# A change to a kernel

A Trainium2 kernel in Tile. Each change is traced through the code before it is run; then its result is given, and at the end why.

## The inputs

From the reference program:

~~~python
D_MODEL = 1024
BATCH = 1
SEQ = 512
DEPTH = 2
CHUNK = 64
Q_BLOCK = 128
N_HEADS = 4
HEAD_DIM = 128
BRANCH_W = N_HEADS * HEAD_DIM
RET_DK = HEAD_DIM
RET_DV = HEAD_DIM
GLA_DK = HEAD_DIM // 2
GLA_DV = HEAD_DIM
GLA_LOWRANK = 16
GLA_TAU = 16.0
FOX_D = HEAD_DIM
N_BRANCH = 3
D_FF = 2816
CONV_W = 3
ROPE_BASE = 10000.0
EPS = 1e-6
IN_SPLITS = (
    N_HEADS * RET_DK, N_HEADS * RET_DK, N_HEADS * RET_DV, N_HEADS * RET_DV,
    N_HEADS * GLA_DK, N_HEADS * GLA_DK, N_HEADS * GLA_DV, GLA_LOWRANK, N_HEADS * GLA_DV,
    N_HEADS * FOX_D, N_HEADS * FOX_D, N_HEADS * FOX_D, N_HEADS,
)
IN_W = sum(IN_SPLITS)
kernel_name = 'hybrid_ret_gla_fox_adaln_convffn'
F32 = jnp.float32
_drawn_inputs = setup_inputs
def setup_inputs(seed: int = 0) -> dict:
    key = jax.random.key(seed)
    ks = jax.random.split(key, 24)
    def nrm(k, shape, scale):
        return jax.random.normal(k, shape, F32) * scale
    L, D = DEPTH, D_MODEL
    return {
        'x': nrm(ks[0], (BATCH, SEQ, D), 1.0),
        'c': nrm(ks[1], (BATCH, D), 1.0),
        'norm1_g': 1.0 + nrm(ks[2], (L, D), 0.02),
        'norm2_g': 1.0 + nrm(ks[3], (L, D), 0.02),
        'w_ada': nrm(ks[4], (L, D, 6 * D), 0.5 * D ** -0.5),
        'b_ada': nrm(ks[5], (L, 6 * D), 0.02),
        'w_in': nrm(ks[6], (L, D, IN_W), D ** -0.5),
        'w_gla_a2': nrm(ks[7], (L, GLA_LOWRANK, N_HEADS * GLA_DK), GLA_LOWRANK ** -0.5),
        'b_gla_a': nrm(ks[8], (L, N_HEADS * GLA_DK), 0.1),
        'b_fox_f': 1.0 + nrm(ks[9], (L, N_HEADS), 0.1),
        'ret_norm_g': 1.0 + nrm(ks[10], (L, N_HEADS * RET_DV), 0.02),
        'gla_norm_g': 1.0 + nrm(ks[11], (L, GLA_DV), 0.02),
        'q_norm_g': 1.0 + nrm(ks[12], (L, FOX_D), 0.02),
        'k_norm_g': 1.0 + nrm(ks[13], (L, FOX_D), 0.02),
        'w_br': nrm(ks[14], (L, N_BRANCH, BRANCH_W, D), BRANCH_W ** -0.5),
        'w_mg': nrm(ks[15], (L, D, N_BRANCH * D), D ** -0.5),
        'b_mg': nrm(ks[16], (L, N_BRANCH * D), 0.02),
        'w_o': nrm(ks[17], (L, D, D), D ** -0.5),
        'w_up': nrm(ks[18], (L, D, 2 * D_FF), D ** -0.5),
        'w_conv': nrm(ks[19], (L, CONV_W, D_FF), CONV_W ** -0.5),
        'b_conv': nrm(ks[20], (L, D_FF), 0.02),
        'w_down': nrm(ks[21], (L, D_FF, D), D_FF ** -0.5),
    }
def setup_inputs(seed=0):
    import zlib
    import numpy as np
    out = dict(_drawn_inputs(seed))
    spreads = {}
    factors = {'norm1_g': 5.813,
     'norm2_g': 6.748,
     'b_gla_a': 7.698,
     'b_fox_f': 8.0,
     'ret_norm_g': 8.0,
     'gla_norm_g': 8.0,
     'q_norm_g': 8.0,
     'k_norm_g': 8.0,
     'b_mg': 8.0,
     'b_conv': 8.0}
    for name, (base, spread) in spreads.items():
        noise = np.random.default_rng([zlib.crc32(name.encode()), seed]).standard_normal(out[name].shape)
        drawn = base * np.exp(spread * noise) if base else spread * noise
        out[name] = jnp.asarray(drawn.astype(out[name].dtype))
    for name, factor in factors.items():
        out[name] = (out[name] * factor).astype(out[name].dtype)
    return out
~~~

## The kernel

This version passes the check below. Parts that the changes do not touch are left out, as marked.

~~~python
from contextlib import ExitStack
import concourse.bass as bass
import concourse.tile as tile
from concourse import mybir
from concourse._compat import with_exitstack
F32 = mybir.dt.float32
F32R = mybir.dt.float32r
BF16 = mybir.dt.bfloat16
AF = mybir.ActivationFunctionType
ALU = mybir.AluOpType
AX = mybir.AxisListType
E_ = ("e", 0)
P0 = ("p", 0)
P1 = ("p", 1)
P2 = ("p", 2)
L = 2
W0, W1, W2 = 10, 5, 10
K0, K1 = 2, 5
GB0 = 8
S0, S1, S2, S3 = 5, 2, 10, 8
NA = 3
D = 1024
S = 512
NH = 4
HD = 128
DFF = 2816
KD = D // 128
KFF = DFF // 128
NB = S // 128
EPS = 1e-6
GKW = 276
UW = 1024
PC = {}
# ... lines 34 to 37 left out
    _o += _w
NP = _o
CC = {}
_o = 0
for _n, _w in (("ident", 128), ("suf", 128), ("mask", 128), ("ind", 2),
               ("eps", 1), ("heps", 1), ("one", 1), ("mhalf", 1)):
    CC[_n] = (_o, _w)
    _o += _w
NC = _o
H0 = slice(0, S // 2)
H1 = slice(S // 2, S)
def _plan():
    v, w = [], [0]
    def plain(n):
        for _ in range(n):
            v.append(("r", w[0], None))
            w[0] += 1
    def pair():
        b = w[0]
        a11, a21, a12, a22 = ((b + 2 * i, b + 2 * i + 1) for i in range(4))
        for dst, src in ((a11, None), (a21, a22), (a12, None), (a21, a11), (a11, a21), (a21, a12), (a22, None)):
            for i in range(2):
                v.append(("r", dst[i], None if src is None else src[i]))
        w[0] += 8
    for _ in range(L):
        plain(8 + 3 + 2)
        pair()
        pair()
        plain(12 + 36 + 8 + 6 + 2 * (KFF - 3) + KFF)
    lim, m = [0], 0
    for t in v:
        m = max(m, t[1] + 1)
        lim.append(m)
    return v, lim
@with_exitstack
def tile_hybrid_layers(ctx: ExitStack, tc: tile.TileContext, xT, cvec, wall, wada, par, a2, cst, tabs, out):
    nc = tc.nc
    PS = bass.MemoryType.PSUM
    const = ctx.enter_context(tc.tile_pool(name="const", bufs=1))
    slots = ctx.enter_context(tc.tile_pool(name="slots", bufs=NSLOT))
    wr_p = ctx.enter_context(tc.tile_pool(name="wr", bufs=6))
    wh_p = ctx.enter_context(tc.tile_pool(name="wh", bufs=5))
    wl_p = ctx.enter_context(tc.tile_pool(name="wl", bufs=5))
    sm_p = ctx.enter_context(tc.tile_pool(name="sm", bufs=2))
    dr_p = ctx.enter_context(tc.tile_pool(name="dr", bufs=2, space=bass.MemoryType.DRAM))
    psm = ctx.enter_context(tc.tile_pool(name="psm", bufs=8 - NA, space=PS))
    psa = ctx.enter_context(tc.tile_pool(name="psa", bufs=NA, space=PS))
    V, A, G, T, Q = nc.vector, nc.scalar, nc.gpsimd, nc.tensor, nc.sync
    def slot(nm, dt=F32):
        return slots.tile([128, S], dt, tag="slot", name=nm)
    def bm(nm="bm"):
        return psm.tile([128, S], F32, tag="m", name=nm)
    live = [0]
    def free(n=1):
        live[0] -= n
    def ba(nm="ba"):
        live[0] += 1
        return psa.tile([128, S], F32, tag="a", name=nm)
    C = const.tile([128, NC], F32, tag="cst", name="cst")
    def cc(n):
        o, w = CC[n]
        return C[:, o:o + w]
    P_l = [const.tile([128, NP], F32, tag=f"par{l}", name=f"par{l}") for l in range(L)]
    def pp(l, n, i=0, w=1):
        o, _ = PC[n]
        return P_l[l][:, o + i:o + i + w]
    mod = [const.tile([128, 48], F32, tag=f"mod{l}", name=f"mod{l}") for l in range(L)]
    der = [const.tile([128, 32], F32, tag=f"der{l}", name=f"der{l}") for l in range(L)]
    a2t = [const.tile([21, 256], F32, tag=f"a2{l}", name=f"a2{l}") for l in range(L)]
    cact = const.tile([128, D], F32, tag="cact", name="cact")
    ones = const.tile([128, 128], F32, tag="ones", name="ones")
    onesr = const.tile([128, 128], F32R, tag="onesr", name="onesr")
    warm = const.tile([128, S], BF16, tag="warm", name="warm")
# ... lines 111 to 114 left out
    NU = len(plan)
    def dbg(*a):
        if DBG:
            print(*a, tickcount[0], "unit", cur[0])
    endv, accs, last = {}, [], {}
    for i, t in enumerate(plan):
        if t[2] is not None:
            accs.append((i, t[1], t[2], last.get(t[1], -1)))
        endv[t[1]] = last[t[1]] = i
    def dma_to(u, soft=False):
        while state["dma"] < wlim[min(u, NU)]:
            i = state["dma"]
            if soft and sum(endv[k] >= state["lo"] for k in range(i)) >= 6:
                return
            raw[i] = wr_p.tile([128, UW], F32, tag="wr", name="wr")
            Q.dma_start(out=raw[i], in_=wall[i])
            state["dma"] += 1
    def acc_to(u):
        while accs and accs[0][0] < u and accs[0][3] < state["lo"] and accs[0][1] in raw:
            _, dst, src, _ = accs.pop(0)
            G.dma_start(out=raw[dst], in_=wall[src], accum_op=ALU.add)
    def prep_hi(u):
        while state["prep"] < min(u, NU):
            i = state["prep"]
            dma_to(i + 1)
            acc_to(i + 1)
            hi = wh_p.tile([128, UW], F32R, tag="wh", name="wh")
            A.copy(hi, raw[plan[i][1]])
            wgt[i] = (hi, None)
            state["prep"] += 1
    def prep_lo(u):
        while state["lo"] < min(u, NU):
            i = state["lo"]
            hi = wgt[i][0]
            lo = wl_p.tile([128, UW], F32R, tag="wl", name="wl")
            V.tensor_tensor(lo, raw[plan[i][1]], hi.bitcast(F32), op=ALU.subtract)
            wgt[i] = (hi, lo)
            state["lo"] += 1
            acc_to(i + 6)
    def prep_to(u):
        prep_hi(u)
        prep_lo(u)
# ... lines 157 to 159 left out
    def ada_dma():
        if ada_jobs and not ada_raw:
            l, b, post = ada_jobs.pop(0)
            r = wr_p.tile([128, D], F32, tag="wr", name="ar")
            Q.dma_start(out=r, in_=wada[l * 48 + b])
            ada_raw.append((l, b, post, r))
    def ada_sum(l, b, r):
        V.scalar_tensor_tensor(out=r, in0=r, scalar=1.0, in1=cact, op0=ALU.mult, op1=ALU.mult,
                               accum_out=mod[l][:, b:b + 1])
    def ada_step():
        if ada_raw:
            l, b, post, r = ada_raw.pop(0)
            ada_sum(l, b, r)
            if post:
                post()
        ada_dma()
    def ada_need(l, sec):
        while any(j[:2] <= (l, sec * 8 + 7) for j in ada_raw + ada_jobs):
            ada_step()
    def ada_fin(l, sec, k0, k1):
        m = mod[l][:, sec * 8 + k0:sec * 8 + k1]
        b = pp(l, "bada", sec * 8 + k0, k1 - k0)
        if sec in (1, 4):
            V.scalar_tensor_tensor(out=m, in0=m, scalar=1.0, in1=b, op0=ALU.add, op1=ALU.add)
            V.tensor_tensor(m, m, pp(l, "g1" if sec == 1 else "g2", k0, k1 - k0), op=ALU.mult)
        else:
            V.tensor_tensor(m, m, b, op=ALU.add)
    for l in range(L):
        for sec in ((0, 1, 2, 3, 4, 5) if l else (2, 3, 4, 5)):
            for b in range(8):
                ada_jobs.append((l, sec * 8 + b, (lambda l=l, sec=sec: ada_fin(l, sec, 0, 8)) if b == 7 else None))
    def setup_layer(l):
        Q.dma_start(out=P_l[l], in_=par[l])
        Q.dma_start(out=a2t[l], in_=a2[l])
    def derive(l):
        d = der[l]
        V.tensor_scalar(d[:, 0:24], pp(l, "bmg", 0, 24), 0.5, None, op0=ALU.mult)
        V.tensor_scalar(d[:, 24:28], pp(l, "retg", 0, 4), 0.5, None, op0=ALU.mult)
        V.tensor_scalar(d[:, 28:29], pp(l, "glag"), 0.5, None, op0=ALU.mult)
        V.tensor_scalar(d[:, 29:30], pp(l, "qg"), float(HD) ** -0.5, None, op0=ALU.mult)
    pend = []
    active = []
    queue = []
    def flush():
        while pend:
            pend.pop(0)()
    def advance(kind):
        for g in list(active):
# ... lines 208 to 216 left out
            if g[1] is None:
                active.remove(g)
    def tick(n=1, fl=True):
        for g in active:
            g[2] = False
        if cool[0] > 0:
            cool[0] -= 1
        if queue and len(active) < 8 and cool[0] == 0:
            it, cool[0] = queue.pop(0)
            active.append([it, next(it), False])
        advance("e")
        if fl:
            flush()
        advance("p")
        if ada_on[0] and tickcount[0] % 2 == 1:
            ada_step()
        tickcount[0] += 1
        if DBG:
            print("T", tickcount[0], len(active), len(queue), live[0], cur[0], [g[0].__name__ for g in active])
    tickcount = [0]
    cool = [0]
    ada_on = [True]
    def drain():
        flush()
        while active or queue:
            tick(1)
    def mm3(o, wh, wl, ah, al, first, last):
        T.matmul(o, lhsT=wh, rhs=ah, start=first, stop=False)
        T.matmul(o, lhsT=wh, rhs=al, start=False, stop=False)
        T.matmul(o, lhsT=wl, rhs=ah, start=False, stop=last)
    cur = [0]
    depth = [3]
    far = [1]
    def ahead():
        prep_to(cur[0] + depth[0])
        dma_to(cur[0] + depth[0] + far[0], far[0] > 1)
    def unit():
        u = cur[0]
        prep_to(u + 1)
        cur[0] += 1
        return wgt.pop(u)
    def col_block(act, evac, half=True, ticks=1):
        ahead()
        wh, wl = unit()
        o = bm()
        for kc in range(KD):
            sl = slice(kc * 128, kc * 128 + 128)
            mm3(o, wh[:, sl], wl[:, sl], act[kc][0], act[kc][1], kc == 0, kc == KD - 1)
            if kc == 3:
                tick(ticks)
        pend.append(lambda: evac(o))
        tick(ticks, False)
    HS = (slice(0, S // 2), slice(S // 2, S))
    FULL = slice(0, S)
    def square_acc(k, acc, ts=FULL):
        if k == 0:
            A.activation(acc[:, ts], x[k][:, ts], AF.Square)
        else:
            t = slot("sq")
            A.activation(t[:, ts], x[k][:, ts], AF.Square)
            V.tensor_tensor(acc[:, ts], acc[:, ts], t[:, ts], op=ALU.add)
    class Norm:
        def __init__(self, acc):
            self.acc = acc
            self.ps = bm("nrm")
            self.pb = bm("nrmb")
            self.rb = slot("rb")
            self.v = sm_p.tile([128, 4], F32, tag="v", name="v")
            self.r = sm_p.tile([128, 4], F32, tag="r", name="r")
        def sums(self, b0, b1):
            for b in range(b0, b1):
                T.matmul(self.ps[:, b:b + 1], lhsT=self.acc[:, b * 128:b * 128 + 128], rhs=ones[:, 0:1],
                         start=True, stop=True)
            v, r = self.v[:, b0:b1], self.r[:, b0:b1]
            V.tensor_scalar(v, self.ps[:, b0:b1], 1.0 / D, EPS, op0=ALU.mult, op1=ALU.add)
            G.tensor_tensor(r, v, cc("mhalf").to_broadcast([128, b1 - b0]), op=ALU.pow)
        def spread(self, b0, b1, copy=True):
            for b in range(b0, b1):
                T.matmul(self.pb[:, b * 128:b * 128 + 128], lhsT=self.r[:, b:b + 1].to_broadcast([128, 128]),
                         rhs=cc("ident"), start=True, stop=True)
            if copy:
                self.copy(b0, b1)
        def copy(self, b0, b1):
            ts = slice(b0 * 128, b1 * 128)
            A.copy(self.rb[:, ts], self.pb[:, ts])
    def h_alloc():
        return [(slot("hhi", F32R), slot("hlo", F32R)) for _ in range(KD)]
    tks = {}
    xs = {}
    def h_a(l, sec, k, rb, h, ts):
        Acol = mod[l][:, (sec + 1) * 8 + k:(sec + 1) * 8 + k + 1]
        Bcol = mod[l][:, sec * 8 + k:sec * 8 + k + 1]
        t = tks.get((l, k)) if sec == 0 else None
        if t is None:
            t = slot("ht")
        if sec == 0:
            tks[l, k] = t
        V.scalar_tensor_tensor(out=t[:, ts], in0=x[k][:, ts], scalar=Acol, in1=rb[:, ts], op0=ALU.mult, op1=ALU.mult)
        A.activation(h[k][0][:, ts], t[:, ts], AF.Identity, bias=Bcol)
        return t
    def h_b(l, sec, k, t, h, ts):
        Bcol = mod[l][:, sec * 8 + k:sec * 8 + k + 1]
        V.scalar_tensor_tensor(out=h[k][1][:, ts], in0=t[:, ts], scalar=Bcol, in1=h[k][0][:, ts].bitcast(F32),
                               op0=ALU.add, op1=ALU.subtract)
    def ada0_load(k):
        for i in (1, 0):
            for q in range(2):
                ada0[k, i, q] = slot("ad")
                Q.dma_start(out=ada0[k, i, q], in_=wada[i * 8 + k, :, q * S:q * S + S])
    def ada0_part(kc, i):
        part = sm_p.tile([128, 2], F32, tag="part", bufs=4, name="part")
        for q in range(2):
            r = ada0[kc, i, q]
            V.scalar_tensor_tensor(out=r, in0=r, scalar=1.0, in1=cact[:, q * S:q * S + S], op0=ALU.mult,
                                   op1=ALU.mult, accum_out=part[:, q:q + 1])
        return part
    def ada0_fin(kc, i, part, E):
        m = mod[0][:, i * 8 + kc:i * 8 + kc + 1]
        E.tensor_tensor(m, part[:, 0:1], part[:, 1:2], op=ALU.add)
        E.tensor_tensor(m, m, pp(0, "bada", i * 8 + kc), op=ALU.add)
        if i:
            E.tensor_scalar(m, m, 1.0, None, op0=ALU.add)
            E.tensor_tensor(m, m, pp(0, "g1", kc), op=ALU.mult)
    def ada0_sum(kc, i, E=G):
        ada0_fin(kc, i, ada0_part(kc, i), E)
    def head_group(l, sec, nm, h, half):
        live[0] += NA
        GB = GB0 if not half else 6
        depth[0] = 1
        banks = [psa.tile([128, S], F32, tag="a", name="ga") for _ in range(NA)] + [bm() for _ in range(GB - NA)]
        got = {}
        def mms(kc, hf, bs=range(GB)):
            ts = FULL if hf is None else HS[hf]
            fl = [kc * GB + b for b in bs]
            for f in fl:
                if f // 8 not in got:
                    got[f // 8] = unit()
            for n, (wi, hi) in enumerate(((0, 0), (1, 0), (0, 1))):
                for f in fl:
                    T.matmul(banks[f % GB][:, ts], lhsT=got[f // 8][wi][:, (f % 8) * 128:(f % 8) * 128 + 128],
                                 rhs=h[kc][hi][:, ts], start=kc == 0 and hf != 1 and n == 0,
                                 stop=kc == KD - 1 and n == 2, skip_group_check=hf is not None)
# ... lines 359 to 387 left out
            def hc(n=1):
                for _ in range(n):
                    if hq:
                        kc, hf = hq.pop(0)
                        hp.append((kc, hf, h_a(l, sec, kc, nm.rb, h, HS[hf])))
                    if hp and (len(hp) > 1 or not hq):
                        kc, hf, t = hp.pop(0)
                        h_b(l, sec, kc, t, h, HS[hf])
# ... lines 396 to 415 left out
    def tail_blocks(js, n, wof, act, upd, sq, acc, nxt):
# ... lines 417 to 421 left out
        for hf in (0, 1):
            for j in js:
                for kc in range(n):
                    def f(hf=hf, j=j, kc=kc):
                        wh, wl = wof(j, kc)
                        mm3(os[j, hf][:, HS[hf]], wh, wl, act[kc][0][:, HS[hf]], act[kc][1][:, HS[hf]], kc == 0, kc == n - 1)
                        if kc == n - 1:
                            upd(j, os[j, hf], HS[hf])
                            sq(j, acc, HS[hf])
                    todo[hf].append(f)
        for f in todo[0]:
            f()
        t = todo[1]
        nm = Norm(acc)
        for i, f in enumerate(t):
            f()
            if i == S0:
# ... lines 439 to 447 left out
        return nm
    def split(src, nm, scale=None):
        hi = slot(nm + "h", F32R)
        lo = slot(nm + "l", F32R)
        if scale is None:
            A.copy(hi, src)
            V.tensor_tensor(lo, src, hi.bitcast(F32), op=ALU.subtract)
        else:
            A.activation(hi, src, AF.Copy, scale=scale)
            V.scalar_tensor_tensor(out=lo, in0=src, scalar=scale, in1=hi.bitcast(F32), op0=ALU.mult, op1=ALU.subtract)
        return hi, lo
    def layer(l, nm, h):
        R = {}
        def qk_norm(i):
# ... lines 462 to 472 left out
            y, t, v = slot("qy"), sq, slot("qv")
            A.activation(y, ps, AF.Ln, bias=cc("eps"), scale=1.0 / HD)
            A.activation(v, ps, AF.Identity, bias=cc("heps"), scale=-0.5 / HD)
            A.activation(y, y, AF.Exp, scale=-0.5)
            A.activation(t, y, AF.Square)
            G.tensor_tensor(t, t, v, op=ALU.mult)
            yield E_
            free()
            V.scalar_tensor_tensor(out=y, in0=t, scalar=1.5, in1=y, op0=ALU.add, op1=ALU.mult)
            g = der[l][:, 29:30] if i < 4 else pp(l, "kg")
            V.scalar_tensor_tensor(out=raw_t, in0=raw_t, scalar=g, in1=y, op0=ALU.mult, op1=ALU.mult)
            R["qn", i] = True
# ... lines 485 to 489 left out
        def qk_evac(i):
            def f(o):
                R["qk", i] = slot("qk")
                if i % 2:
                    A.copy(R["qk", i], o)
                else:
                    V.tensor_copy(R["qk", i], o)
                queue.append((qk_norm(i), 2))
            return f
        A.preload_act_table_set("natural_log_exp_and_others")
        for i, o in enumerate(banks):
            qk_evac(i)(o)
        cool[0] = 8
        ahead()
        free(NA)
        tabd = sm_p.tile([128, 8], F32, tag="tabd", name="tabd")
        V.tensor_tensor(tabd[:, 0:4], mod[l][:, 4:8], mod[l][:, 0:4], op=ALU.subtract)
        V.tensor_scalar(tabd[:, 4:8], mod[l][:, 4:8], -1.0, None, op0=ALU.mult)
        tt = {}
        tmid = {}
        def t_sum(k):
            ta, tb = slot("ta"), slot("tb")
            c, d = tks.pop((l, k)), tks.pop((l, k + 4))
            V.tensor_tensor(ta[:, H0], c[:, H0], c[:, H1], op=ALU.subtract)
            V.scalar_tensor_tensor(out=ta[:, H1], in0=d[:, H1], scalar=-1.0, in1=ta[:, H0], op0=ALU.mult,
# ... lines 515 to 520 left out
            A.copy(ah[:, H0], ta[:, H0])
            A.activation(ah[:, H1], ta[:, H1], AF.Identity, bias=tabd[:, 4 + k:5 + k])
            A.copy(bh, tb)
            tmid[k] = ta, tb, ah, bh
        def t_low(k):
            ta, tb, ah, bh = tmid.pop(k)
            al, bl = slot("tal", F32R), slot("tbl", F32R)
            V.tensor_tensor(al[:, H0], ta[:, H0], ah[:, H0].bitcast(F32), op=ALU.subtract)
            V.scalar_tensor_tensor(out=al[:, H1], in0=ta[:, H1], scalar=tabd[:, 4 + k:5 + k],
                                   in1=ah[:, H1].bitcast(F32), op0=ALU.add, op1=ALU.subtract)
            V.tensor_tensor(bl, tb, bh.bitcast(F32), op=ALU.subtract)
            tt[k, 1], tt[k, 2] = (ah, al, 0), (ah, al, 256)
            tt[k, 3], tt[k, 4] = (bh, bl, 0), (bh, bl, 256)
        def pair_group(done):
            flush()
            while live[0] > NA - 1:
                tick()
            q = {}
            for k in range(4):
                q[k, 11], q[k, 12] = (*h[k], 0), (*h[k], 256)
                q[k, 21], q[k, 22] = (*h[k + 4], 0), (*h[k + 4], 256)
            bA, bB = [bm(), bm()], [bm(), bm()]
            o11, o12, o21, o22 = ([slot("pr"), slot("pr")] for _ in range(4))
            def prod(banks, key, first, evac):
                us = []
                for t in range(2):
                    flush()
                    prep_lo(cur[0] + 3 - t)
                    prep_hi(cur[0] + 4 - t)
                    dma_to(cur[0] + 10, True)
                    if not t:
                        us = [unit(), unit()]
                    for k in range(4):
                        ah, al, o = q[k, key] if key > 4 else tt[k, key]
                        ts = slice(o + t * 128, o + t * 128 + 128)
                        wh, wl = us[k // 2]
                        ws = slice((k % 2) * S, (k % 2) * S + S)
                        T.matmul(banks[t], lhsT=ah[:, ts], rhs=wh[:, ws], start=first and k == 0, stop=False,
                                 skip_group_check=True)
                        T.matmul(banks[t], lhsT=ah[:, ts], rhs=wl[:, ws], start=False, stop=False,
                                 skip_group_check=True)
                        T.matmul(banks[t], lhsT=al[:, ts], rhs=wh[:, ws], start=False, stop=k == 3,
                                 skip_group_check=True)
                        if k == 1 and not t:
                            tick()
                    pend.append(lambda t=t: evac(t))
            prod(bA, 11, True, lambda t: A.copy(o11[t], bA[t]))
            prod(bB, 1, True, lambda t: A.copy(o22[t], bB[t]))
            while live[0] > NA - 1:
                tick()
            bC = [bm(), ba()]
            def e11(t):
                V.tensor_tensor(o11[t], o11[t], bC[t], op=ALU.add)
                if t:
                    free()
            prod(bC, 21, True, e11)
            prod(bA, 2, False, lambda t: A.copy(o12[t], bA[t]))
            prod(bA, 3, False, lambda t: V.scalar_tensor_tensor(out=o22[t], in0=bA[t], scalar=-1.0, in1=o22[t],
                                                                op0=ALU.mult, op1=ALU.subtract))
            prod(bB, 22, False, lambda t: V.tensor_tensor(o12[t], o12[t], bB[t], op=ALU.add))
            def e21(t):
                A.activation(o21[t], bA[t], AF.Copy, scale=-1.0)
                if t:
                    done(o11 + o12, o21 + o22)
            prod(bA, 4, False, e21)
        TS = [lambda: t_sum(0), lambda: (t_sum(1), t_low(0)), lambda: (t_sum(2), t_low(1)),
              lambda: (t_sum(3), t_low(2)), lambda: t_low(3)]
        def tok_group(nunits, kper, width, evac, extra):
            flush()
            os = [bm() for _ in range(NB)]
            k = 0
            for _ in range(nunits):
                ahead()
                extra.pop(0)()
                wh, wl = unit()
                for kk in range(min(kper, KD - k)):
                    ws = slice(kk * width, kk * width + width)
                    for b in range(NB):
                        bs = slice(b * 128, b * 128 + 128)
                        o = os[b][:, 0:width]
# ... lines 601 to 604 left out
                    if kk == 0:
                        tick()
                tick(1, False)
            for b in range(NB):
                pend.append(lambda b=b: evac(b, os[b]))
        def gk_evac(b, o):
            if b == 0:
                R["gk"] = [slot("gk"), slot("gk")]
                R["sml"] = sm_p.tile([128, NB, 20], F32, tag="sml", name="sml")
            A.copy(R["gk"][b // 2][:, (b % 2) * 256:(b % 2) * 256 + 256], o[:, 0:256])
            V.tensor_copy(R["sml"][:, b, :], o[:, 256:276])
            if b == NB - 1:
                queue.append((gates_item(), 1))
                queue.append((la_item(0), 1))
                queue.append((la_item(1), 1))
                for hh in range(NH):
                    for ib in range(NB):
                        queue.append((fox_item(hh, ib), 1 + ib // 2))
        def gates_item():
            yield P1
            ps = ba("smT")
            for b in range(NB):
                T.transpose(ps[0:20, b * 128:b * 128 + 128], in_=R["sml"][:, b, :], identity=cc("ident"))
            yield E_
            gl = slot("glrT")
            V.memset(gl[0:32, :], 1.0)
            V.tensor_copy(gl[0:20, :], ps[0:20, :])
            free()
            e = slot("fe")
            m = slot("fm")
            fb = pp(l, "foxb")[0:4]
            A.activation(e[0:4], gl[0:4], AF.Abs, bias=fb)
            A.activation(e[0:4], e[0:4], AF.Exp, scale=-1.0)
            A.activation(e[0:4], e[0:4], AF.Ln, bias=cc("one")[0:4])
            V.tensor_scalar(m[0:4], gl[0:4], fb, 0.0, op0=ALU.add, op1=ALU.min)
            yield E_
            R["glrT"] = gl
            V.tensor_tensor(m[0:4], m[0:4], e[0:4], op=ALU.subtract)
            V.memset(e[0:4], 1.0)
            cum = slot("cum")
            V.tensor_tensor_scan(cum[0:4], e[0:4], m[0:4], 0.0, op0=ALU.mult, op1=ALU.add)
            yield P1
            pc = ba("cumc")
            for b in range(NB):
                T.transpose(pc[:, b * 4:b * 4 + 4], in_=cum[0:4, b * 128:b * 128 + 128],
                            identity=cc("ident")[0:4, 0:4])
            cd = dr_p.tile([NH, S], F32, tag="cumd", name="cumd")
            G.dma_start(out=cd, in_=cum[0:NH])
            cb = [slot("cumb") for _ in range(NH)]
            for hh in range(NH):
                G.dma_start(out=cb[hh], in_=cd[hh:hh + 1, None, :].to_broadcast([1, 128, S]))
            yield E_
            R["cumc"] = sm_p.tile([128, 16], F32, tag="cumc", name="cumc")
            V.tensor_copy(R["cumc"], pc[:, 0:16])
            free()
            R["cumb"] = cb
# ... lines 661 to 663 left out
        def la_item(bp):
            yield ("p", 1, lambda: ["glrT" in R])
            ps = ba("la")
            for j in range(2):
                b = 2 * bp + j
                T.matmul(ps[:, j * 256:j * 256 + 256], lhsT=R["glrT"][0:21, b * 128:b * 128 + 128], rhs=a2t[l],
                         start=True, stop=True)
            yield E_
            e, la = slot("lae"), slot("la")
            A.activation(e, ps, AF.Abs)
            A.activation(e, e, AF.Exp, scale=-1.0)
            A.activation(e, e, AF.Ln, bias=cc("one"))
            V.tensor_scalar(la, ps, 0.0, None, op0=ALU.min)
            free()
            yield E_
            V.tensor_tensor(la, la, e, op=ALU.subtract)
            yield P2
            pS, pa = ba("laS"), ba("lan")
            for j in range(2):
                T.matmul(pS[:, j * 256:j * 256 + 256], lhsT=cc("suf"), rhs=la[:, j * 256:j * 256 + 256],
                         start=True, stop=True)
            for p in range(2):
                for j in range(2):
                    o = p * 4 + j * 2
                    T.matmul(pa[:, o:o + 2], lhsT=la[:, j * 256 + p * 128:j * 256 + p * 128 + 128], rhs=cc("ind"),
                             start=True, stop=True)
            yield E_
            A.activation(e, pS, AF.Exp, scale=1.0 / 16.0)
            an = sm_p.tile([128, 8], F32, tag=f"an{bp}", name="an")
            A.activation(an, pa[:, 0:8], AF.Exp, scale=1.0 / 16.0)
            R["an"][bp] = an
            free(2)
            yield E_
            V.tensor_tensor(e, e, R["gk"][bp], op=ALU.mult)
            R["kd"][bp] = e
        def fox_item(hh, ib):
            w = (ib + 1) * 128
            qn, kn = R["qk", hh], R["qk", 4 + hh]
            yield ("p", 1, lambda: [("qn", hh) in R, ("qn", 4 + hh) in R, "cumb" in R, ("fv", NB - 1) in R])
            ps = ba("fs")
            T.matmul(ps[:, 0:w], lhsT=qn[:, ib * 128:w], rhs=kn[:, 0:w], start=True, stop=True)
            yield E_
            lt = slot("fl")
            st = sm_p.tile([128, 3], F32, tag="fst", bufs=6, name="fst")
            V.scalar_tensor_tensor(out=lt[:, 0:w], in0=ps[:, 0:w], scalar=R["cumc"][:, ib * 4 + hh:ib * 4 + hh + 1],
                                   in1=R["cumb"][hh][:, 0:w], op0=ALU.add, op1=ALU.subtract)
            V.tensor_tensor(lt[:, w - 128:w], lt[:, w - 128:w], cc("mask"), op=ALU.add)
            V.tensor_reduce(st[:, 0:1], lt[:, 0:w], axis=AX.X, op=ALU.max, negate=True)
            free()
            A.activation(lt[:, 0:w], lt[:, 0:w], AF.Exp, bias=st[:, 0:1], accum_out=st[:, 1:2])
            yield E_
            V.reciprocal(st[:, 2:3], st[:, 1:2])
            A.activation(lt[:, 0:w], lt[:, 0:w], AF.Copy, scale=st[:, 2:3])
            yield P1
            pt = ba("fT")
            for j in range(ib + 1):
                T.transpose(pt[:, j * 128:j * 128 + 128], in_=lt[:, j * 128:j * 128 + 128], identity=cc("ident"))
            yield E_
            pT = slot("fpT")
            A.copy(pT[:, 0:w], pt[:, 0:w])
            free()
            yield P0 if ib else P1
            if ib == 0:
                R["fo", hh] = ba("fo")
            po = R["fo", hh]
            for j in range(ib + 1):
                T.matmul(po[:, ib * 128:ib * 128 + 128], lhsT=R["fv", j][:, hh * 128:hh * 128 + 128],
                         rhs=pT[:, j * 128:j * 128 + 128], start=j == 0, stop=j == ib)
            if ib < NB - 1:
                return
            yield E_
            R["br", 2, hh] = split(po, "fb")
            free()
        def rot_evac(nm, i):
            def f(o):
                r = slot(nm)
                t = slot("rt")
                V.tensor_tensor(t[0:64], o[64:128], R["sin"][0:64], op=ALU.mult)
                V.tensor_tensor(t[64:128], o[0:64], R["sin"][64:128], op=ALU.mult)
                V.tensor_tensor(r, o, R["cos"], op=ALU.mult)
                G.tensor_tensor(r, r, t, op=ALU.add)
                R[nm, i] = r
            return f
        def gate_evac(nm, i):
            def f(o):
                g = slot(nm)
                A.activation(g, o, AF.Tanh, scale=0.5)
                V.scalar_tensor_tensor(out=g, in0=g, scalar=1.0, in1=o, op0=ALU.add, op1=ALU.mult)
                R[nm, i] = g
            return f
        def gq_evac(i):
            def f(o):
                R["gq", i] = slot("gq")
                A.activation(R["gq", i], o, AF.Copy, scale=0.125)
            return f
        R["st"] = {}
        def kv_item(p, half):
# ... lines 761 to 785 left out
            R["std", p, half] = True
        def head_out(br, hh, os, rs, mean, gain, gate):
            for b in range(NB):
                o = os[:, b * 128:b * 128 + 128]
# ... lines 790 to 807 left out
        def gla_item(hh):
            p, e = hh // 2, hh % 2
            yield ("p", 1, lambda: [("std", p, 1) in R, ("gq", p) in R])
            po = ba("go")
            for n in range(8):
                r0 = (n % 2) * 64
                T.matmul(po[r0:r0 + 64, (n // 2) * 128:(n // 2) * 128 + 128],
                         lhsT=R["gq", p][e * 64:e * 64 + 64, n * 64:n * 64 + 64],
                         rhs=R["st"][p, n // 4][e * 64:e * 64 + 64, (n % 4) * 128:(n % 4) * 128 + 128],
                         start=True, stop=True)
            yield E_
            os, dump = slot("gos"), slot("gsq")
            st = sm_p.tile([128, 8], F32, tag="gst", bufs=4, name="gst")
            for b in range(NB):
                A.activation(dump[:, b * 128:b * 128 + 128], po[:, b * 128:b * 128 + 128], AF.Square,
                             accum_out=st[:, b:b + 1])
            V.tensor_copy(os, po)
            free()
            yield E_
            V.tensor_scalar(st[:, 0:4], st[:, 0:4], 1.0 / HD, EPS, op0=ALU.mult, op1=ALU.add)
            G.tensor_tensor(st[:, 4:8], st[:, 0:4], cc("mhalf").to_broadcast([128, 4]), op=ALU.pow)
            yield ("e", 0, lambda: [("gg", hh) in R])
            yield from head_out(1, hh, os, st[:, 4:8], None, der[l][:, 28:29], R["gg", hh])
        def ret_item(hh, jb):
            w = S - jb * 128
            yield ("p", 1, lambda: [("rq", hh) in R, ("rk", hh) in R, ("rv", NB - 1) in R, ("dec", hh) in R])
            ps = ba("rs")
            T.matmul(ps[:, 0:w], lhsT=R["rk", hh][:, jb * 128:jb * 128 + 128], rhs=R["rq", hh][:, jb * 128:S],
                     start=True, stop=True)
            yield E_
            pt = slot("rP")
            V.tensor_tensor(pt[:, 0:w], ps[:, 0:w], R["dec", hh][:, 0:w], op=ALU.mult)
            R["rP", hh, jb] = pt
            free()
            yield P0 if jb else P1
            if jb == 0:
                R["ro", hh] = ba("ro")
            po = R["ro", hh]
            for j in range(jb + 1):
                T.matmul(po[:, jb * 128:jb * 128 + 128],
                         lhsT=R["rP", hh, j][:, (jb - j) * 128:(jb - j) * 128 + 128],
                         rhs=R["rv", j][:, hh * 128:hh * 128 + 128], start=j == 0, stop=j == jb)
            if jb < NB - 1:
                return
            yield E_
            os, dump = slot("ros"), slot("rsq")
            st = sm_p.tile([128, 12], F32, tag="rst", bufs=4, name="rst")
            for b in range(NB):
                A.activation(os[:, b * 128:b * 128 + 128], po[:, b * 128:b * 128 + 128], AF.Identity,
                             accum_out=st[:, b:b + 1])
            free()
            yield E_
            V.tensor_scalar(st[:, 0:4], st[:, 0:4], -1.0 / HD, None, op0=ALU.mult)
            for b in range(NB):
                A.activation(dump[:, b * 128:b * 128 + 128], os[:, b * 128:b * 128 + 128], AF.Square,
                             bias=st[:, b:b + 1], accum_out=st[:, 4 + b:5 + b])
            yield E_
            V.tensor_scalar(st[:, 4:8], st[:, 4:8], 1.0 / HD, EPS, op0=ALU.mult, op1=ALU.add)
            G.tensor_tensor(st[:, 8:12], st[:, 4:8], cc("mhalf").to_broadcast([128, 4]), op=ALU.pow)
            yield from head_out(0, hh, os, st[:, 8:12], st[:, 0:4], der[l][:, 24 + hh:25 + hh], R["rg"])
        for i in range(len(banks), 8):
            col_block(h, qk_evac(i))
        far[0] = 3
        tok_group(3, 3, GKW, gk_evac, TS)
        col_block(h, gq_evac(0))
        TS.pop(0)()
        col_block(h, gq_evac(1))
        for f in TS:
            f()
        def fg_done(f, g):
            for b in range(NB):
                R["fv", b], R["gv", b] = f[b], g[b]
            for p in range(2):
                for half in range(2):
                    queue.append((kv_item(p, half), 1))
        def r_done(v, g):
            R["rg"] = []
            for b in range(NB):
                t = slot("rg")
                A.activation(t, g[b], AF.Tanh, scale=0.5)
                V.scalar_tensor_tensor(out=t, in0=t, scalar=1.0, in1=g[b], op0=ALU.add, op1=ALU.mult)
                R["rv", b] = v[b]
                R["rg"].append(t)
        pair_group(fg_done)
        R["cos"], R["sin"] = slot("cos"), slot("sin")
        Q.dma_start(out=R["cos"], in_=tabs[0])
        Q.dma_start(out=R["sin"], in_=tabs[1])
        pair_group(r_done)
        tt.clear()
        far[0] = 1
        for i in range(4):
            col_block(h, rot_evac("rq", i))
        for i in range(4):
            col_block(h, rot_evac("rk", i))
        for hh in range(NH):
            R["dec", hh] = slot("dec")
            Q.dma_start(out=R["dec", hh], in_=tabs[2 + hh])
        for hh in range(NH):
            for jb in range(NB):
                queue.append((ret_item(hh, jb), 1))
        for i in range(4):
            col_block(h, gate_evac("gg", i))
        for hh in range(NH):
            queue.append((gla_item(hh), 2))
        ada_on[0] = True
        mixed = [None] * KD
        ma = [None] * KD
        order = (2, 0, 1)
        for bi, br in enumerate(order):
            dbg("mg", bi, br)
            if bi == 2:
                for k in range(KD):
                    x[k] = slot("x")
                    Q.dma_start(out=x[k], in_=xT[k * 128:k * 128 + 128, :] if l == 0 else xs[k])
                for _ in range(200):
                    if not (queue or active):
                        break
                    tick()
            while ("br", br, NH - 1) not in R:
                tick()
            dbg("mg start", bi, br)
            for pr in range(KD // 2):
                gts = {}
                def sg_evac(i, j, gts=gts):
                    def f(o):
                        g = slot("mg")
                        A.activation(g, o, AF.Tanh, scale=0.5, bias=der[l][:, i * 8 + j:i * 8 + j + 1])
                        gts[j] = g
                    return f
                for j in (2 * pr, 2 * pr + 1):
                    col_block(h, sg_evac(br, j))
                ahead()
                wh, wl = unit()
                for jj in range(2):
                    j = 2 * pr + jj
                    o = bm()
                    for kc in range(NH):
                        sl = slice((jj * 4 + kc) * 128, (jj * 4 + kc) * 128 + 128)
                        bh, bl = R["br", br, kc]
                        mm3(o, wh[:, sl], wl[:, sl], bh, bl, kc == 0, kc == NH - 1)
                    def y_evac(o=o, j=j, bi=bi, gts=gts):
                        if bi == 0:
                            mixed[j] = slot("mix")
                            V.scalar_tensor_tensor(out=mixed[j], in0=gts[j], scalar=1.0, in1=o, op0=ALU.add,
                                                   op1=ALU.mult)
                        else:
                            g = gts[j]
                            V.scalar_tensor_tensor(out=g, in0=g, scalar=1.0, in1=o, op0=ALU.add, op1=ALU.mult)
                            V.tensor_tensor(mixed[j], mixed[j], g, op=ALU.add)
                            if bi == 2:
                                ma[j] = split(mixed[j], "mx", 0.5)
                    if jj:
                        tick(1, False)
                    pend.append(y_evac)
        flush()
        drain()
        h.clear()
        def updater(sec):
            def f(j, o, ts=FULL):
                V.scalar_tensor_tensor(out=x[j][:, ts], in0=o[:, ts], scalar=mod[l][:, sec * 8 + j:sec * 8 + j + 1],
                                       in1=x[j][:, ts], op0=ALU.mult, op1=ALU.add)
            return f
# ... lines 970 to 972 left out
        NT = 3
        for j in range(KD - NT):
            def up_evac(o, j=j):
                upd(j, o)
                square_acc(j, acc2)
# ... lines 978 to 986 left out
        def first_h(sec, ll, hh):
            return lambda nm: h_b(ll, sec, 0, h_a(ll, sec, 0, nm.rb, hh, HS[0]), hh, HS[0])
        nm2 = tail_blocks(range(KD - NT, KD), KD,
                          lambda j, kc: (tw[j][0][:, kc * 128:kc * 128 + 128], tw[j][1][:, kc * 128:kc * 128 + 128]),
                          ma, upd, square_acc, acc2, first_h(3, l, h2))
        act = [None] * KFF
        def ff_evac(j, pu, pg):
            t = slot("fu")
            A.activation(t, pu, AF.Identity, bias=pp(l, "cb", j), scale=pp(l, "cw2", j))
            V.scalar_tensor_tensor(out=t[:, 1:S], in0=pu[:, 0:S - 1], scalar=pp(l, "cw1", j), in1=t[:, 1:S],
                                   op0=ALU.mult, op1=ALU.add)
            V.scalar_tensor_tensor(out=t[:, 2:S], in0=pu[:, 0:S - 2], scalar=pp(l, "cw0", j), in1=t[:, 2:S],
                                   op0=ALU.mult, op1=ALU.add)
            A.activation(t, t, AF.Silu)
            V.tensor_tensor(t, t, pg, op=ALU.mult)
            act[j] = split(t, "fa")
        fb = head_group(l, 3, nm2, h2, True)
        ahead()
        for j in range(3):
            pend.append(lambda j=j: ff_evac(j, fb[2 * j], fb[2 * j + 1]))
        free(NA)
        for j in range(3, KFF):
            hold = {}
            def pu_evac(o, hold=hold):
                hold["u"] = o
            def pg_evac(o, hold=hold, j=j):
                ff_evac(j, hold["u"], o)
# ... lines 1014 to 1018 left out
        def upd5(j, o, ts=FULL):
            upd5x(j, o, ts)
            if l < L - 1:
                if j not in xs:
                    xs[j] = dr_p.tile([128, S], F32, tag=f"xs{j}", bufs=1, name="xs")
                G.dma_start(out=xs[j][:, ts], in_=x[j][:, ts])
# ... lines 1025 to 1028 left out
        def wd(j, kc):
            f = j * KFF + kc
            if f // 8 not in got:
                ahead()
                got[f // 8] = unit()
            sl = slice((f % 8) * 128, (f % 8) * 128 + 128)
            return got[f // 8][0][:, sl], got[f // 8][1][:, sl]
        def store(j, ts=FULL):
            Q.dma_start(out=out[j * 128:j * 128 + 128, ts], in_=x[j][:, ts])
# ... lines 1038 to 1044 left out
            def dn_evac(o=o, j=j):
                upd5(j, o)
                if last:
                    store(j)
                else:
                    square_acc(j, acc3)
# ... lines 1051 to 1076 left out
        def heat(n):
            for _ in range(n):
                T.matmul(wps, lhsT=warm[:, 0:128], rhs=warm, start=True, stop=True)
# ... lines 1080 to 1099 left out
NSLOT = 65
DBG = 0
def _layout(inputs):
# ... lines 1103 to 1106 left out
    o = 0
    for n, w in (("rq", 512), ("rk", 512), ("rv", 512), ("rg", 512), ("gq", 256), ("gk", 256), ("gv", 512),
                 ("glr", 16), ("gg", 512), ("fq", 512), ("fk", 512), ("fv", 512), ("ff", 4)):
        offs[n] = (o, o + w)
        o += w
    def blk(w, j):
        m = w[:, j * 128:(j + 1) * 128]
        return m.reshape(-1, 128, 128)
    units = []
    def put(tiles):
        units.append(np.concatenate(list(tiles), axis=1))
    for l in range(L):
        sec = {n: w_in[l][:, a:b] for n, (a, b) in offs.items()}
        qk = np.concatenate([sec["fq"], sec["fk"]], axis=1)
        gb = 6 if l else GB0
        flat = [blk(qk, b)[k] for k in range(KD) for b in range(gb)]
        for i in range(0, len(flat), 8):
            put(flat[i:i + 8])
        for b in range(gb, 8):
            put(blk(qk, b))
        def tok(w, kper):
            wd = w.shape[1]
            for k0 in range(0, KD, kper):
                t = [w[k * 128:(k + 1) * 128] for k in range(k0, min(k0 + kper, KD))]
                n = sum(a.shape[1] for a in t)
                if n < UW:
                    t.append(np.zeros((128, UW - n), np.float32))
                put(t)
        def cols(w):
            for j in range(w.shape[1] // 128):
                put(blk(w, j))
        def quarters(a, b):
            hk = KD // 2
            for w, k0 in ((a, 0), (b, 0), (a, hk), (b, hk)):
                for k in (k0, k0 + 2):
                    put([w[k * 128:k * 128 + 128], w[k * 128 + 128:k * 128 + 256]])
        tok(np.concatenate([sec["gk"], sec["ff"], sec["glr"]], axis=1), 3)
        cols(sec["gq"])
        quarters(sec["fv"], sec["gv"])
        quarters(sec["rv"], sec["rg"])
        cols(sec["rq"])
        cols(sec["rk"])
        cols(sec["gg"])
        for br in (2, 0, 1):
            wg = f["w_mg"][l][:, br * D:(br + 1) * D]
            wb = f["w_br"][l, br]
            for pr in range(KD // 2):
                put(blk(wg, 2 * pr))
                put(blk(wg, 2 * pr + 1))
                put(list(blk(wb, 2 * pr)) + list(blk(wb, 2 * pr + 1)))
        cols(f["w_o"][l])
        wu = f["w_up"][l][:, :DFF]
        wg = f["w_up"][l][:, DFF:]
        grp = [blk(w, j) for j in range(3) for w in (wu, wg)]
        flat = [grp[b][k] for k in range(KD) for b in range(6)]
        for i in range(0, 48, 8):
            put(flat[i:i + 8])
        for j in range(3, KFF):
            put(blk(wu, j))
            put(blk(wg, j))
        tiles = [t for j in range(KD) for t in blk(f["w_down"][l], j)]
        for i in range(0, len(tiles), 8):
            put(tiles[i:i + 8])
    wall = np.stack(units)
    wada = np.ascontiguousarray(f["w_ada"].transpose(0, 2, 1)).reshape(L * 48, 128, D)
    par = np.zeros((L, 128, NP), np.float32)
    def pcol(l, n, v):
        a, w = PC[n]
        par[l, :, a:a + w] = v.reshape(w, 128).T
# ... lines 1176 to 1192 left out
    def cput(n, v):
        a, w = CC[n]
        cst[:, a:a + w] = v
    ar = np.arange(128)
    same = (ar[:, None] // 64) == (ar[None, :] // 64)
# ... lines 1198 to 1216 left out
    intra = i // 64 == j // 64
    for hh in range(NH):
        dec = np.where(intra, np.exp(np.abs(i - j) * lg[hh]), np.where(later, np.exp((i - j) * lg[hh]), 0.0))
        tabs[2 + hh] = dec * float(HD) ** -0.5
# ... lines 1221 to 1224 left out
def kernel(**inputs):
# ... lines 1226 to 1232 left out
    args = [nc.dram_tensor(n, a.shape, _mybir.dt.from_np(a.dtype), kind="ExternalInput").ap() for n, a in arrays.items()]
    out = nc.dram_tensor("out", (D, S), _mybir.dt.float32, kind="ExternalOutput").ap()
# ... lines 1235 to 1239 left out
~~~

## The check

Each version is built for the chip and then run in the instruction-level simulator with its race detector on. The run must end, and the outputs must be finite and agree with the reference within bounds. A version can fail by a data race, a semaphore race, a deadlock, NaN or inf, wrong values, a read of memory that it has not written, or a refusal by the build. The simulator fills memory that was never written with NaN and refuses most reads of bytes that still belong to an earlier tile. Tile gives a tile its slot at its first write; tiles of one tag take their slots in the order in which the code first writes them, while other ready work may be reordered; a deadlock over slots is found when the kernel is built. The race detector takes semaphore waits and drains, with what follows from them, as order. Queue order serves between TensorE's matmuls and transposes, except in the row-tile case below; on another engine it does not order a compute instruction's write after an earlier compute instruction's read, whatever the distance. It also counts as data races, when nothing orders them, two engines on one PSUM bank and 32-partition quadrant, reads included; two matmuls from different row tiles of one tiling mode into one bank and quadrant; and two Pool instructions in which different Q7 cores both read or both write the same 16 partitions, the cores being counted from each operand's start partition. A wait on an engine's compute instruction covers its earlier compute instructions. Most reads of SBUF or PSUM bytes last written under another tensor's name are refused, padding included.

## Change 1, to the kernel above

~~~diff
--- before.py
+++ after.py
@@ -62,8 +62,9 @@
     for _ in range(L):
         plain(8 + 3 + 2)
         pair()
+        plain(12)
         pair()
-        plain(12 + 36 + 8 + 6 + 2 * (KFF - 3) + KFF)
+        plain(36 + 8 + 6 + 2 * (KFF - 3) + KFF)
     lim, m = [0], 0
     for t in v:
         m = max(m, t[1] + 1)
@@ -499,7 +500,7 @@
         A.preload_act_table_set("natural_log_exp_and_others")
         for i, o in enumerate(banks):
             qk_evac(i)(o)
-        cool[0] = 8
+        cool[0] = 12 if l else 8
         ahead()
         free(NA)
         tabd = sm_p.tile([128, 8], F32, tag="tabd", name="tabd")
@@ -531,7 +532,7 @@
             V.tensor_tensor(bl, tb, bh.bitcast(F32), op=ALU.subtract)
             tt[k, 1], tt[k, 2] = (ah, al, 0), (ah, al, 256)
             tt[k, 3], tt[k, 4] = (bh, bl, 0), (bh, bl, 256)
-        def pair_group(done):
+        def pair_group(done, nt):
             flush()
             while live[0] > NA - 1:
                 tick()
@@ -561,7 +562,7 @@
                                  skip_group_check=True)
                         T.matmul(banks[t], lhsT=al[:, ts], rhs=wh[:, ws], start=False, stop=k == 3,
                                  skip_group_check=True)
-                        if k == 1 and not t:
+                        if k == 1 and t < nt:
                             tick()
                     pend.append(lambda t=t: evac(t))
             prod(bA, 11, True, lambda t: A.copy(o11[t], bA[t]))
@@ -888,13 +889,10 @@
                 V.scalar_tensor_tensor(out=t, in0=t, scalar=1.0, in1=g[b], op0=ALU.add, op1=ALU.mult)
                 R["rv", b] = v[b]
                 R["rg"].append(t)
-        pair_group(fg_done)
+        pair_group(fg_done, 1)
         R["cos"], R["sin"] = slot("cos"), slot("sin")
         Q.dma_start(out=R["cos"], in_=tabs[0])
         Q.dma_start(out=R["sin"], in_=tabs[1])
-        pair_group(r_done)
-        tt.clear()
-        far[0] = 1
         for i in range(4):
             col_block(h, rot_evac("rq", i))
         for i in range(4):
@@ -902,17 +900,20 @@
         for hh in range(NH):
             R["dec", hh] = slot("dec")
             Q.dma_start(out=R["dec", hh], in_=tabs[2 + hh])
-        for hh in range(NH):
-            for jb in range(NB):
-                queue.append((ret_item(hh, jb), 1))
         for i in range(4):
             col_block(h, gate_evac("gg", i))
         for hh in range(NH):
             queue.append((gla_item(hh), 2))
+        pair_group(r_done, 2)
+        tt.clear()
+        far[0] = 1
+        for hh in range(NH):
+            for jb in range(NB):
+                queue.append((ret_item(hh, jb), 1))
         ada_on[0] = True
         mixed = [None] * KD
         ma = [None] * KD
-        order = (2, 0, 1)
+        order = (2, 1, 0)
         for bi, br in enumerate(order):
             dbg("mg", bi, br)
             if bi == 2:
@@ -1143,11 +1144,11 @@
         tok(np.concatenate([sec["gk"], sec["ff"], sec["glr"]], axis=1), 3)
         cols(sec["gq"])
         quarters(sec["fv"], sec["gv"])
-        quarters(sec["rv"], sec["rg"])
         cols(sec["rq"])
         cols(sec["rk"])
         cols(sec["gg"])
-        for br in (2, 0, 1):
+        quarters(sec["rv"], sec["rg"])
+        for br in (2, 1, 0):
             wg = f["w_mg"][l][:, br * D:(br + 1) * D]
             wb = f["w_br"][l, br]
             for pr in range(KD // 2):
~~~

### Trace

**Step 1, the hunks in order.**
- `_plan`: 12 plain units go between the two pairs. Touches unit indices and `wr`.
- `cool[0] = 12 if l else 8`: item start times.
- `pair_group(done, nt)` and `t < nt`: one or two ticks per `prod`.
- Layer body: rq, rk, dec and gg, and the queueing of gla items, move before the second pair. `tt.clear()`, `far[0] = 1` and the ret items follow it. Touches tag `slot` (65 buffers of 128 x 512), tag `m` (5 banks), tag `a` (3 banks).
- `order = (2, 1, 0)`: merge order.
- `_layout`: `quarters(rv, rg)` after gg, branch order (2, 1, 0).

**Step 2, do plan and layout agree?** Plan per layer: 13 plain, 8 pair raws, 12 plain, 8 pair raws, then the rest. Layout: 8 qk units, 3 tok, 2 gq, 8 `quarters`, 4 rq + 4 rk + 4 gg = 12, 8 `quarters`, then 36 merge units. For l = 1, 6 units plus 2 blocks again give 8. The code consumes units in that order: `unit()` in 12 `col_block`s, then 14 virtual units in `pair_group`. The indices match.

**Step 3, merge order.** The loop waits on `("br", br, NH - 1) not in R` and the layout writes w_mg and w_br as (2, 1, 0). The `bi == 2` drain covers items still queued. Summation order changes only rounding. This place is consistent.

**Step 4, raw weights.** With `far[0]` still 3 over the 12 blocks, `dma_to(..., True)` stops at six raws whose `endv` is at or past `state["lo"]`. That line limits the look-ahead against `bufs=6`. The accumulation into `raw[dst]` keeps its test `accs[0][3] < state["lo"]`. No new hazard shows.

**Step 5, which slots now stay live over the moved blocks?** `h` is 8 x 2 = 16 slots, read by `q[k, ...]` in the second pair and by the merge. `tt` holds ah, al, bh, bl for k = 0..3: 16 slots, last read by keys 1 to 4 of the second `pair_group`. Previously those 16 were released before rq was written; now rq, rk, dec and gg are written while all 16 wait for later matmuls. That removed release is the question: does the total stay within `NSLOT = 65`?

**Step 6, item starts by tick, layer 0.** `cool[0] = 8`, so the first qk_norm is popped at tick 8. Each has cool 2: ticks 8, 10, ..., 22. Then gates at 24, la at 25 and 26. Fox items have cool `1 + ib // 2`: head 0 at 27, 28, 29, 31; head 1 from 33; head 2 from 39; head 3 from 45, last at 49. The kv items start about 51 and gla about 55. These are earliest times; `len(active) < 8` and the three `a` banks can only delay them.

Code ticks: tok_group 2 x 3 = 6, two gq blocks 4, so 10. The first pair: seven `prod`s with nt = 1, so 17. Eight rq and rk blocks at 2 ticks give 33; gg gives 41. The loops `while live[0] > NA - 1` add some ticks, each ending once two banks or fewer are counted. Layer 1 has two more qk blocks (4 ticks) and `cool` 4 larger, so it lines up the same way.

**Step 7, count at the last rk evacuation, near tick 34.**
- `h` 16, `tt` 16: 32.
- First pair results fv 4, gv 4: 40. gv is read by kv items, not started; fv by fox.
- `cos`, `sin` 2: 42, read by this last evacuation.
- rq 4, rk 4: 50, read by ret items, which are queued only after the second pair.
- `R["qk"]` 8: 58, minus those of finished heads.
- gq 2: 60. gk or kd 2: 62.
- `cumb` 4: 66.
Head 0 of fox, if finished, gives up two qk and one cumb and adds two `fb` slots: 65. The `rt` temporary and at least one `fl` or `fpT` of head 1 make 66 or more.

**Step 8, does a later tick count rescue it?** Suppose extra ticks carry the rk stage. Then dec adds 4 while cos and sin give back 2, and gg adds 4: h 16 + tt 16 + fv, gv 8 + rq, rk, dec, gg 16 = 56, with gq 2 and kd 2 = 60. Near tick 41, fox head 2 is in progress: qk 4, cumb 2, br2 of two heads 4, so 70. Even with fox wholly done and kv done, the first two products of the second pair write o11 and o22: 32 + 16 + 4 + gq 2 + st 4 (taking one slot per (p, half); the bodies are partly left out) + br2 8 = 66. Fitting needs gla heads finished by roughly tick 45, whose earliest start is 55. Ten to twenty extra ticks from the `live` loops are not likely: a fox item holds its `fs` and `fT` banks for about one tick each.

Comparison with the passing order: at the end of gg it held h 16, fv, gv, rv, rg 16, rq, rk, dec, gg 16, gq and kd 4, plus about 9 for fox, near 61 plus temporaries. The constant 65 agrees with that count; 16 further slots do not fit.

**Step 9, is the shortage a cycle or only a delay?** Tiles of tag `slot` are first written in code order, so a fox item coming later cannot write `fl` or `fpT` ahead of the blocked tile and cannot free its head. Releasing `tt` needs the matmuls of the second pair. Those write `bA` and `bB` of tag `m`, which follow the banks of the gg blocks. The gg evacuations write `slot(nm)` and are blocked, so four of the five `m` banks stay held; with a blocked rk evacuation all five do. The pair needs four banks. Even if it got one, `A.copy(o11[t], bA[t])` needs a slot behind the blocked one. So slot waits for tt's readers, they wait for banks, and the banks wait for slots.

**Step 10, remaining places.** ada steps on `wr`: where `ada_on` is cleared is left out, so nothing is concluded. `t < nt` reads the default-bound local correctly. ret items wait on `("rv", NB - 1) in R` and the dec, rq and rk keys, all set earlier.

**Step 11, weighing.** Unit order, branch order and raw reuse close by counts. The slot total goes past 65 between the rk blocks and the first products of the second pair, under every plausible tick count, and the wait closes into a cycle found when the kernel is built. The remaining doubt is the unseen item bodies and the ticks spent in the `live` loops. A deadlock over slots is the forecast.

Verdict before the run: it deadlocks (chance of passing: 14 in 100).

### Result

The version deadlocked.

~~~text
DeadlockException: Deadlock detected!
Tile cumb_1616 (needed by I-1620, InstDMACopy from kernel.py::656) is waiting for a slot of tag 'slot' of pool 'slots' (bufs=65); all of that tag's slots are held by cos_1320, cumb_1613, cumb_1614, cumb_1615, gk_889, gk_890, gq_955, gq_979, hhi_123, hhi_125, hhi_127, hhi_129, hhi_131, hhi_133, hhi_135, hhi_137, hlo_124, hlo_126, hlo_128, hlo_130, hlo_132, hlo_134, hlo_136, hlo_138, la_1595, la_1601, lae_1594, lae_1600, pr_985, pr_986, pr_987, pr_988, pr_989, pr_990, pr_991, pr_992, qk_673, qk_675, qk_677, qk_679, qk_681, qk_683, qk_685, qk_687, rq_1395, rq_1450, rq_1503, rq_1570, sin_1321, tah [cut]
Tile lan_1679 (needed by I-1682, InstMatmult from kernel.py::689) is waiting for a slot of tag 'a' of pool 'psa' (bufs=3); all of that tag's slots are held by fs_1650, fs_1652, laS_1678.
If the tiles on a line above must be live at the same time, raise bufs= for their tag or give some of them another tag.
  line 1236, in kernel: with _tile.TileContext(nc) as tc:
~~~

## Trying a fix

Steps 5, 7 and 9 found it: the 16 `tt` tiles stay held. The uncut names before `tah` total 49; 16 `tt` tiles, likely the cut part, make 65, so `cumb_1616` waits. The repair spills `ta`/`tb`, rebuilds `tt`, drains items and defers `dec`.

~~~diff
--- before.py
+++ after.py
@@ -509,4 +509,5 @@
         tt = {}
         tmid = {}
+        td = {}
         def t_sum(k):
             ta, tb = slot("ta"), slot("tb")
@@ -524,4 +525,17 @@
             A.copy(bh, tb)
             tmid[k] = ta, tb, ah, bh
+            for i, s in enumerate((ta, tb)):
+                td[k, i] = dr_p.tile([128, S], F32, tag=f"td{k}_{i}", bufs=1, name="td")
+                G.dma_start(out=td[k, i], in_=s)
+        def t_load(k):
+            ta, tb = slot("ta"), slot("tb")
+            Q.dma_start(out=ta, in_=td[k, 0])
+            Q.dma_start(out=tb, in_=td[k, 1])
+            ah, bh = slot("tah", F32R), slot("tbh", F32R)
+            A.copy(ah[:, H0], ta[:, H0])
+            A.activation(ah[:, H1], ta[:, H1], AF.Identity, bias=tabd[:, 4 + k:5 + k])
+            A.copy(bh, tb)
+            tmid[k] = ta, tb, ah, bh
+            t_low(k)
         def t_low(k):
             ta, tb, ah, bh = tmid.pop(k)
@@ -891,4 +905,5 @@
                 R["rg"].append(t)
         pair_group(fg_done, 1)
+        tt.clear()
         R["cos"], R["sin"] = slot("cos"), slot("sin")
         Q.dma_start(out=R["cos"], in_=tabs[0])
@@ -898,14 +913,17 @@
         for i in range(4):
             col_block(h, rot_evac("rk", i))
-        for hh in range(NH):
-            R["dec", hh] = slot("dec")
-            Q.dma_start(out=R["dec", hh], in_=tabs[2 + hh])
         for i in range(4):
             col_block(h, gate_evac("gg", i))
         for hh in range(NH):
             queue.append((gla_item(hh), 2))
+        drain()
+        for k in range(4):
+            t_load(k)
         pair_group(r_done, 2)
         tt.clear()
         far[0] = 1
+        for hh in range(NH):
+            R["dec", hh] = slot("dec")
+            Q.dma_start(out=R["dec", hh], in_=tabs[2 + hh])
         for hh in range(NH):
             for jb in range(NB):
~~~

The first `tt` set ends with the first pair, which gives 16 slots back to the rq, rk and gg blocks. After `drain()`, `h` 16, rq and rk 8 and two branches 16 make 40; rebuilt `tt` 16 and pair outputs 8 make 64 of 65. The risks are that single spare slot, unseen item bodies, and ada steps on tag `wr` if `ada_on` is set there. The count favours a pass. Chance of passing: 72 in 100.

The patched version passed the check.

The run confirms that the deadlock is gone; the patched version was not run on a chip. The spill is a cure: the first `tt` set ends before the rq blocks. No run tested spill, `drain()` and later `dec` apart. After `drain()`, the second pair's ticks find no queued item to advance, so the part of the change that ran items under `pair_group(r_done, 2)` is lost. The counts rest partly on item bodies that are left out.

## Why change 1 failed

The rule that decides is the check's: slots of one tag go out in the order of first writes in the code, and a slot comes back only after the last use of its tile. A last reader that only comes later in the code may still run ahead on another engine; one that depends, through any tile or bank, on the blocked first write can never make room for it. By the code, the last readers of `tt` are matmuls of the second pair, whose `m` banks follow those of the rk and gg blocks. The evacuations of these blocks write `slot` tiles that come behind `cumb_1616`. Before the change, `pair_group(r_done)` stood ahead of the rq blocks, so the last readers of `tt` came before those first writes and, in layer 0, by the ticks of step 6, before the `cumb` tiles.

On a chip. The build stops while the instructions are being ordered, so no program exists and nothing reaches a chip.

The trace in hindsight. The forecast was right. Step 5 found the lost release; steps 7 to 9 made it a shortage and a cycle.

Step 11, "between the rk blocks and the first products of the second pair": the block came earlier, at the fourth `cumb`, with four rq and no rk held.

Step 10, "default-bound local": `nt` is an argument of `pair_group` read through the closure.

The link of step 9 through the `m` banks is read from the code; the message names only `slot` and `a`. Step 9, "The pair needs four banks": `bC = [bm(), ba()]` takes a fifth `m` bank and an `a` bank. Step 7 left out la and lae, four slots held at the block. Steps 7 and 8 guessed at fox and kv progress; the body of `fox_item` is printed, that of `kv_item` is partly left out. The patched version keeps the moved blocks, the unit order and the branch order (2, 1, 0), and no second fault showed in them.

To carry over. When a block that is the last reader of long-lived tiles is moved later, add those tiles to the count at every first write it now follows, including short-lived ones from interleaved items, and check which waiting tiles sit behind the blocked one in code order.
